# State-space layer: the gated output of groups 0 to 6 is transposed by DMA as two 16-bit planes and reassembled when it is split for the output projection

A Trainium2 kernel in Tile, reviewed for correctness before it was run.

## The reference

~~~python
import math
import jax
import jax.numpy as jnp
from jax import lax
import numpy as np
D_MODEL = 2048
BATCH = 1
SEQ = 256
DEPTH = 2
N_MIXERS = 3
ROPE_THETA = 500000.0
ROPE_FRACTION = 4
Q_BLOCK = 128
NORM_EPS = 1e-6
ADA_CHUNKS = 6
FFN_HIDDEN = -(-8 * D_MODEL // (3 * 256)) * 256
DA_HEADS = D_MODEL // 128
DA_QK_DIM = 64
DA_V_DIM = 2 * DA_QK_DIM
DA_Q_COLS = DA_HEADS * 2 * DA_QK_DIM
DA_IN = 2 * DA_Q_COLS + DA_HEADS * DA_V_DIM
SSD_INNER = 2 * D_MODEL
SSD_HEAD_DIM = 64
SSD_HEADS = SSD_INNER // SSD_HEAD_DIM
SSD_GROUPS = 8
SSD_HPG = SSD_HEADS // SSD_GROUPS
SSD_STATE = 128
SSD_CONV = 4
SSD_CHUNK = 128
SSD_CONV_DIM = SSD_INNER + 2 * SSD_GROUPS * SSD_STATE
SSD_IN = SSD_INNER + SSD_CONV_DIM + SSD_HEADS
SA_HEADS = D_MODEL // 128
SA_KV_HEADS = 4
SA_HEAD_DIM = 128
SA_REP = SA_HEADS // SA_KV_HEADS
IDX_HEADS = 16
IDX_DIM = 64
TOPK_MAX = 256
SA_IN = SA_HEADS * SA_HEAD_DIM + 2 * SA_KV_HEADS * SA_HEAD_DIM + IDX_HEADS * IDX_DIM + IDX_DIM + IDX_HEADS
kernel_name = 'hybrid_diffattn_ssd_dsa_block'
def rms_norm(x, g):
    xf = x.astype(jnp.float32)
    y = xf * lax.rsqrt(jnp.mean(xf * xf, axis=-1, keepdims=True) + NORM_EPS)
    return (y * g.astype(jnp.float32)).astype(x.dtype)
def partial_rope(x, positions):
    head_dim = x.shape[-1]
    rot = head_dim // ROPE_FRACTION
    half = rot // 2
    inv_freq = jnp.power(jnp.float32(ROPE_THETA), -jnp.arange(half, dtype=jnp.float32) / half)
    ang = positions.astype(jnp.float32)[..., None] * inv_freq
    ang = ang.reshape(ang.shape[:2] + (1,) * (x.ndim - 3) + (half,))
    cos = jnp.cos(ang).astype(x.dtype)
    sin = jnp.sin(ang).astype(x.dtype)
    x1, x2, rest = x[..., :half], x[..., half:rot], x[..., rot:]
    return jnp.concatenate([x1 * cos - x2 * sin, x2 * cos + x1 * sin, rest], axis=-1)
def to_blocks(t, n_blocks, block):
    return jnp.moveaxis(t.reshape((t.shape[0], n_blocks, block) + t.shape[2:]), 1, 0)
def from_blocks(t):
    t = jnp.moveaxis(t, 0, 1)
    return t.reshape((t.shape[0], t.shape[1] * t.shape[2]) + t.shape[3:])
def diff_attention(h, positions, w_in, w_out, q_norm_g, k_norm_g, lq1, lk1, lq2, lk2, subln_g, lambda_init):
    bsz, seq, _ = h.shape
    proj = h @ w_in
    q, k, v = jnp.split(proj, [DA_Q_COLS, 2 * DA_Q_COLS], axis=-1)
    q = partial_rope(rms_norm(q.reshape(bsz, seq, DA_HEADS, 2, DA_QK_DIM), q_norm_g), positions)
    k = partial_rope(rms_norm(k.reshape(bsz, seq, DA_HEADS, 2, DA_QK_DIM), k_norm_g), positions)
    v = v.reshape(bsz, seq, DA_HEADS, DA_V_DIM)
    lam = (jnp.exp(jnp.sum(lq1.astype(jnp.float32) * lk1.astype(jnp.float32)))
           - jnp.exp(jnp.sum(lq2.astype(jnp.float32) * lk2.astype(jnp.float32))) + lambda_init)
    scale = DA_QK_DIM ** -0.5
    nb = seq // Q_BLOCK
    k_pos = jnp.arange(seq)
    def block(args):
        qb, start = args
        q_pos = start + jnp.arange(Q_BLOCK)
        s = jnp.einsum('bqhcd,bkhcd->bhcqk', qb, k).astype(jnp.float32) * scale
        s = jnp.where(k_pos[None, :] <= q_pos[:, None], s, -jnp.inf)
        p = jax.nn.softmax(s, axis=-1)
        a = p[:, :, 0] - lam * p[:, :, 1]
        return jnp.einsum('bhqk,bkhd->bqhd', a.astype(v.dtype), v)
    o = from_blocks(lax.map(block, (to_blocks(q, nb, Q_BLOCK), jnp.arange(nb) * Q_BLOCK)))
    o = rms_norm(o, subln_g) * (1.0 - lambda_init)
    return o.reshape(bsz, seq, DA_HEADS * DA_V_DIM) @ w_out
def ssd_chunked_scan(xs, dt, a, bm, cm):
    bsz, seq = xs.shape[:2]
    nc = seq // SSD_CHUNK
    causal = jnp.tril(jnp.ones((SSD_CHUNK, SSD_CHUNK), dtype=bool))
    def step(state, inp):
        xc, dtc, bc, cc = inp
        acum = jnp.cumsum(dtc * a, axis=1)
        seg = acum[:, :, None] - acum[:, None, :]
        decay = jnp.exp(jnp.where(causal[None, :, :, None, None], seg, -jnp.inf))
        xdt = xc * dtc[..., None]
        cb = jnp.einsum('btgn,bsgn->btsg', cc, bc)
        y_intra = jnp.einsum('btsg,btsgh,bsghp->btghp', cb, decay, xdt)
        y_inter = jnp.einsum('btgn,bghpn->btghp', cc, state) * jnp.exp(acum)[..., None]
        to_end = jnp.exp(acum[:, -1:] - acum)
        new_state = (state * jnp.exp(acum[:, -1])[..., None, None]
                     + jnp.einsum('bsgh,bsghp,bsgn->bghpn', to_end, xdt, bc))
        return new_state, y_intra + y_inter
    state0 = jnp.zeros((bsz, SSD_GROUPS, SSD_HPG, SSD_HEAD_DIM, SSD_STATE), jnp.float32)
    inputs = (to_blocks(xs, nc, SSD_CHUNK), to_blocks(dt, nc, SSD_CHUNK),
              to_blocks(bm, nc, SSD_CHUNK), to_blocks(cm, nc, SSD_CHUNK))
    _, ys = lax.scan(step, state0, inputs)
    return from_blocks(ys)
def mamba2_ssd(h, w_in, conv_w, conv_b, dt_bias, a_log, d_skip, norm_g, w_out):
    bsz, seq, _ = h.shape
    proj = h @ w_in
    z, xbc, dt = jnp.split(proj, [SSD_INNER, SSD_INNER + SSD_CONV_DIM], axis=-1)
    xbc = lax.conv_general_dilated(xbc, conv_w[:, None, :].astype(xbc.dtype), window_strides=(1,),
                                   padding=[(SSD_CONV - 1, 0)], dimension_numbers=('NWC', 'WIO', 'NWC'),
                                   feature_group_count=SSD_CONV_DIM) + conv_b
    xbc = jax.nn.silu(xbc)
    xs, bm, cm = jnp.split(xbc, [SSD_INNER, SSD_INNER + SSD_GROUPS * SSD_STATE], axis=-1)
    xs = xs.reshape(bsz, seq, SSD_GROUPS, SSD_HPG, SSD_HEAD_DIM).astype(jnp.float32)
    bm = bm.reshape(bsz, seq, SSD_GROUPS, SSD_STATE).astype(jnp.float32)
    cm = cm.reshape(bsz, seq, SSD_GROUPS, SSD_STATE).astype(jnp.float32)
    dt = jax.nn.softplus(dt.astype(jnp.float32) + dt_bias.astype(jnp.float32))
    dt = dt.reshape(bsz, seq, SSD_GROUPS, SSD_HPG)
    a = -jnp.exp(a_log.astype(jnp.float32)).reshape(SSD_GROUPS, SSD_HPG)
    y = ssd_chunked_scan(xs, dt, a, bm, cm)
    y = y + d_skip.astype(jnp.float32).reshape(SSD_GROUPS, SSD_HPG)[:, :, None] * xs
    y = y.reshape(bsz, seq, SSD_GROUPS, SSD_HPG * SSD_HEAD_DIM).astype(h.dtype)
    y = y * jax.nn.silu(z).reshape(bsz, seq, SSD_GROUPS, SSD_HPG * SSD_HEAD_DIM)
    y = rms_norm(y, norm_g.reshape(SSD_GROUPS, SSD_HPG * SSD_HEAD_DIM))
    return y.reshape(bsz, seq, SSD_INNER) @ w_out
def dsa_attention(h, positions, w_in, w_out, q_norm_g, k_norm_g, idx_k_norm_g):
    bsz, seq, _ = h.shape
    proj = h @ w_in
    o1 = SA_HEADS * SA_HEAD_DIM
    o2 = o1 + SA_KV_HEADS * SA_HEAD_DIM
    o3 = o2 + SA_KV_HEADS * SA_HEAD_DIM
    o4 = o3 + IDX_HEADS * IDX_DIM
    o5 = o4 + IDX_DIM
    q, k, v, qi, ki, wi = jnp.split(proj, [o1, o2, o3, o4, o5], axis=-1)
    q = partial_rope(rms_norm(q.reshape(bsz, seq, SA_HEADS, SA_HEAD_DIM), q_norm_g), positions)
    q = q.reshape(bsz, seq, SA_KV_HEADS, SA_REP, SA_HEAD_DIM)
    k = partial_rope(rms_norm(k.reshape(bsz, seq, SA_KV_HEADS, SA_HEAD_DIM), k_norm_g), positions)
    v = v.reshape(bsz, seq, SA_KV_HEADS, SA_HEAD_DIM)
    qi = partial_rope(qi.reshape(bsz, seq, IDX_HEADS, IDX_DIM), positions)
    ki = partial_rope(rms_norm(ki, idx_k_norm_g), positions)
    wi = wi * (IDX_HEADS ** -0.5)
    k_sel = min(TOPK_MAX, seq // 4)
    nb = seq // Q_BLOCK
    k_pos = jnp.arange(seq)
    b_idx = jnp.arange(bsz)[:, None, None]
    def block(args):
        qb, qib, wib, start = args
        q_pos = start + jnp.arange(Q_BLOCK)
        rel = jax.nn.relu(jnp.einsum('bqhd,bkd->bqhk', qib, ki).astype(jnp.float32) * IDX_DIM ** -0.5)
        score = jnp.einsum('bqh,bqhk->bqk', wib.astype(jnp.float32), rel)
        score = jnp.where((k_pos[None, :] <= q_pos[:, None])[None], score, -jnp.inf)
        _, idx = lax.top_k(score, k_sel)
        ks = k[b_idx, idx]
        vs = v[b_idx, idx]
        s = jnp.einsum('bqgrd,bqkgd->bqgrk', qb, ks).astype(jnp.float32) * SA_HEAD_DIM ** -0.5
        valid = idx <= q_pos[None, :, None]
        s = jnp.where(valid[:, :, None, None, :], s, -jnp.inf)
        p = jax.nn.softmax(s, axis=-1)
        return jnp.einsum('bqgrk,bqkgd->bqgrd', p.astype(vs.dtype), vs)
    o = lax.map(block, (to_blocks(q, nb, Q_BLOCK), to_blocks(qi, nb, Q_BLOCK),
                        to_blocks(wi, nb, Q_BLOCK), jnp.arange(nb) * Q_BLOCK))
    o = from_blocks(o).reshape(bsz, seq, SA_HEADS * SA_HEAD_DIM)
    return o @ w_out
def swiglu(h, w_gate_up, w_down):
    g, u = jnp.split(h @ w_gate_up, 2, axis=-1)
    return (jax.nn.silu(g) * u) @ w_down
def setup_inputs(seed: int = 0) -> dict:
    key = jax.random.key(seed)
    ks = list(jax.random.split(key, 40))
    n_a, n_b, n_c = (len(range(m, DEPTH, N_MIXERS)) for m in range(N_MIXERS))
    def nrm(k, shape, scale):
        return jax.random.normal(k, shape, jnp.float32) * scale
    def gain(k, shape):
        return 1.0 + nrm(k, shape, 0.1)
    dt0 = jnp.exp(jax.random.uniform(ks[24], (n_b, SSD_HEADS), jnp.float32,
                                     minval=math.log(1e-3), maxval=math.log(1e-1)))
    return {
        'x': nrm(ks[0], (BATCH, SEQ, D_MODEL), 1.0),
        'c': nrm(ks[1], (BATCH, D_MODEL), 1.0),
        'positions': (jax.random.randint(ks[2], (BATCH, 1), 0, 1024, dtype=jnp.int32)
                      + jnp.arange(SEQ, dtype=jnp.int32)[None, :]),
        'norm1_g': gain(ks[3], (DEPTH, D_MODEL)),
        'norm2_g': gain(ks[4], (DEPTH, D_MODEL)),
        'ada_w': nrm(ks[5], (DEPTH, D_MODEL, ADA_CHUNKS * D_MODEL), 0.3 * D_MODEL ** -0.5),
        'ada_b': nrm(ks[6], (DEPTH, ADA_CHUNKS * D_MODEL), 0.02),
        'ffn_w_gate_up': nrm(ks[7], (DEPTH, D_MODEL, 2 * FFN_HIDDEN), D_MODEL ** -0.5),
        'ffn_w_down': nrm(ks[8], (DEPTH, FFN_HIDDEN, D_MODEL), FFN_HIDDEN ** -0.5),
        'da_w_in': nrm(ks[9], (n_a, D_MODEL, DA_IN), D_MODEL ** -0.5),
        'da_w_out': nrm(ks[10], (n_a, DA_HEADS * DA_V_DIM, D_MODEL), (DA_HEADS * DA_V_DIM) ** -0.5),
        'da_q_norm_g': gain(ks[11], (n_a, DA_QK_DIM)),
        'da_k_norm_g': gain(ks[12], (n_a, DA_QK_DIM)),
        'da_lambda_q1': nrm(ks[13], (n_a, DA_QK_DIM), 0.1),
        'da_lambda_k1': nrm(ks[14], (n_a, DA_QK_DIM), 0.1),
        'da_lambda_q2': nrm(ks[15], (n_a, DA_QK_DIM), 0.1),
        'da_lambda_k2': nrm(ks[16], (n_a, DA_QK_DIM), 0.1),
        'da_subln_g': gain(ks[17], (n_a, DA_V_DIM)),
        'ssd_w_in': nrm(ks[18], (n_b, D_MODEL, SSD_IN), D_MODEL ** -0.5),
        'ssd_conv_w': nrm(ks[19], (n_b, SSD_CONV, SSD_CONV_DIM), SSD_CONV ** -0.5),
        'ssd_conv_b': nrm(ks[20], (n_b, SSD_CONV_DIM), 0.02),
        'ssd_dt_bias': dt0 + jnp.log(-jnp.expm1(-dt0)),
        'ssd_a_log': jnp.log(jax.random.uniform(ks[21], (n_b, SSD_HEADS), jnp.float32, minval=1.0, maxval=16.0)),
        'ssd_d_skip': gain(ks[22], (n_b, SSD_HEADS)),
        'ssd_norm_g': gain(ks[23], (n_b, SSD_INNER)),
        'ssd_w_out': nrm(ks[25], (n_b, SSD_INNER, D_MODEL), SSD_INNER ** -0.5),
        'sa_w_in': nrm(ks[26], (n_c, D_MODEL, SA_IN), D_MODEL ** -0.5),
        'sa_w_out': nrm(ks[27], (n_c, SA_HEADS * SA_HEAD_DIM, D_MODEL), (SA_HEADS * SA_HEAD_DIM) ** -0.5),
        'sa_q_norm_g': gain(ks[28], (n_c, SA_HEAD_DIM)),
        'sa_k_norm_g': gain(ks[29], (n_c, SA_HEAD_DIM)),
        'sa_idx_k_norm_g': gain(ks[30], (n_c, IDX_DIM)),
    }
def reference(x, c, positions, norm1_g, norm2_g, ada_w, ada_b, ffn_w_gate_up, ffn_w_down,
              da_w_in, da_w_out, da_q_norm_g, da_k_norm_g, da_lambda_q1, da_lambda_k1,
              da_lambda_q2, da_lambda_k2, da_subln_g,
              ssd_w_in, ssd_conv_w, ssd_conv_b, ssd_dt_bias, ssd_a_log, ssd_d_skip, ssd_norm_g, ssd_w_out,
              sa_w_in, sa_w_out, sa_q_norm_g, sa_k_norm_g, sa_idx_k_norm_g):
    c_act = jax.nn.silu(c)
    for i in range(DEPTH):
        kind, j = i % N_MIXERS, i // N_MIXERS
        ada = c_act @ ada_w[i] + ada_b[i]
        shift1, scale1, gate1, shift2, scale2, gate2 = jnp.split(ada[:, None, :], ADA_CHUNKS, axis=-1)
        h = rms_norm(x, norm1_g[i]) * (1.0 + scale1) + shift1
        if kind == 0:
            lambda_init = 0.8 - 0.6 * math.exp(-0.3 * i)
            m = diff_attention(h, positions, da_w_in[j], da_w_out[j], da_q_norm_g[j], da_k_norm_g[j],
                               da_lambda_q1[j], da_lambda_k1[j], da_lambda_q2[j], da_lambda_k2[j],
                               da_subln_g[j], lambda_init)
        elif kind == 1:
            m = mamba2_ssd(h, ssd_w_in[j], ssd_conv_w[j], ssd_conv_b[j], ssd_dt_bias[j], ssd_a_log[j],
                           ssd_d_skip[j], ssd_norm_g[j], ssd_w_out[j])
        else:
            m = dsa_attention(h, positions, sa_w_in[j], sa_w_out[j], sa_q_norm_g[j], sa_k_norm_g[j],
                              sa_idx_k_norm_g[j])
        x = x + gate1 * m
        h = rms_norm(x, norm2_g[i]) * (1.0 + scale2) + shift2
        x = x + gate2 * swiglu(h, ffn_w_gate_up[i], ffn_w_down[i])
    return x
_drawn_inputs = setup_inputs
def setup_inputs(seed=0):
    import zlib
    import numpy as np
    out = dict(_drawn_inputs(seed))
    spreads = {}
    factors = {'da_q_norm_g': 5.763,
     'da_k_norm_g': 6.43,
     'da_lambda_q1': 8.0,
     'da_lambda_k1': 8.0,
     'da_lambda_q2': 8.0,
     'da_lambda_k2': 8.0,
     'da_subln_g': 3.822,
     'ssd_conv_b': 8.0,
     'ssd_d_skip': 5.788,
     'ssd_norm_g': 3.023}
    for name, (base, spread) in spreads.items():
        noise = np.random.default_rng([zlib.crc32(name.encode()), seed]).standard_normal(out[name].shape)
        drawn = base * np.exp(spread * noise) if base else spread * noise
        out[name] = jnp.asarray(drawn.astype(out[name].dtype))
    for name, factor in factors.items():
        out[name] = (out[name] * factor).astype(out[name].dtype)
    return out
~~~

## The kernel before

This version passed the check below.

Parts that the change does not touch are left out, as marked.

~~~python
import math
from collections import deque
from contextlib import ExitStack
import concourse.bass as bass
import concourse.tile as tile
from concourse import mybir
from concourse.bass_isa import ReduceOp
from concourse.masks import make_identity
from concourse._compat import with_exitstack
F32 = mybir.dt.float32
F32R = mybir.dt.float32r
BF16 = mybir.dt.bfloat16
I32 = mybir.dt.int32
U16 = mybir.dt.uint16
AF = mybir.ActivationFunctionType
ALU = mybir.AluOpType
AX = mybir.AxisListType
PSUM = bass.MemoryType.PSUM
D = 2048
T = 256
F = 5632
EPS = 1e-6
NEG = -1.0e30
INV_FREQ = [1.0, 0.1939227432012558, 0.03760603070259094, 0.007292664609849453,
            0.0014142135623842478, 0.00027424818836152554, 5.3182957344688475e-05,
            1.0313385246263351e-05]
LAMBDA_INIT = 0.8 - 0.6 * math.exp(-0.3 * 0)
RAW_BUFS = 7
W_BUFS = 4
RIPE = 1
PACE = 4
EPI = 3
ADA_UNITS = 140
PIECES = {
# ... lines 35 to 41 left out
GRANULES = [(0, 256), (256, 256), (512, 512), (1024, 512), (1536, 512)]
COLUMN_GRANULES = (1, 2, 3, 4)
LAG = 2
# ... lines 45 to 87 left out
def block_kernel(ctx: ExitStack, tc: tile.TileContext, x, c, positions, norm1_g, norm2_g, ada_w, ada_b,
# ... lines 89 to 114 left out
    const = ctx.enter_context(tc.tile_pool(name="const", bufs=1))
    rawp = ctx.enter_context(tc.tile_pool(name="rawp", bufs=RAW_BUFS))
    wp = ctx.enter_context(tc.tile_pool(name="wp", bufs=W_BUFS))
    actp = ctx.enter_context(tc.tile_pool(name="actp", bufs=4))
    rowp = ctx.enter_context(tc.tile_pool(name="rowp", bufs=1))
    t2 = ctx.enter_context(tc.tile_pool(name="t2", bufs=4))
    sm = ctx.enter_context(tc.tile_pool(name="sm", bufs=16))
    psum = ctx.enter_context(tc.tile_pool(name="psum", bufs=4, space=PSUM))
    ctx.enter_context(tc.manual_schedule())
    def bank(tag):
        return psum.tile([128, 512], F32, tag=tag, name=tag, bufs={"mm": 4, "wk": 3, "po": 1}[tag])
    def tmp(name="tmp"):
        return t2.tile([128, 512], F32, tag="t2", name=name)
    def small(n, name="sm"):
        return sm.tile([128, 8], F32, tag="sm", name=name)[:, :n]
    def small128(name):
        return t2.tile([128, 512], F32, tag="t2", name=name)[:, :128]
# ... lines 132 to 203 left out
    def pop():
# ... lines 205 to 208 left out
        if waiting["u"] <= 1:
            low_parts()
        done = fn()
        waiting[kind] -= 1 if done is None else done
        if kind == "u":
            tick()
# ... lines 215 to 220 left out
    def split_unit(w, row, col, n, p=wp):
        raw = rawp.tile([128, 2, 512], F32, tag="raw", name="raw")
        load["dma"] += 1270.0
        sp.dma_start(raw.rearrange("p a n -> p (a n)")[:, :2 * n], w.unit(row, col, n))
        raw = raw.rearrange("p a n -> p (a n)")[:, :2 * n].rearrange("p (a n) -> p a n", n=n)
        wh = p.tile([128, 2, 512], F32R, tag="wh", name="wh", bufs=W_BUFS)
        wl = p.tile([128, 2, 512], F32R, tag="wl", name="wl", bufs=W_BUFS)
        act.copy(wh[:, :, :n], raw)
        low_parts()
        lagging.append(lambda: dve.tensor_tensor(wl[:, :, :n], raw, wh[:, :, :n].bitcast(F32),
                                                 op=ALU.subtract))
        return wh, wl
# ... lines 233 to 241 left out
    def load_raw(ap):
        raw = rawp.tile([128, 2, 512], F32, tag="raw", name="raw").rearrange("p a n -> p (a n)")
        sp.dma_start(raw, ap)
        return raw
    def push_raw(ap, fn):
        while len(stream) > 3:
            stream.popleft()[1]()
        raw = load_raw(ap)
        stream.append([LAG, lambda: fn(raw)])
    def products(ps, hl, half, w, n, first, last):
        h, l = hl
        wh, wl = w
        for a in range(2):
# ... lines 255 to 257 left out
            pe.matmul(ps[:, :n], l[:, k, :], wh[:, a, :n], start=False, stop=last and a == 1)
    def feature_products(bk, hl, half, w, n, first, last):
        h, l = hl
        wh, wl = w
        for a in range(2):
# ... lines 263 to 301 left out
    def act_tiles():
        return (actp.tile([128, 4, 256], F32R, tag="ah", name="ah"),
                actp.tile([128, 4, 256], F32R, tag="al", name="al"))
    def blocks(hl):
        return [tuple(t[:, :, b * 128:(b + 1) * 128] for t in hl) for b in range(2)]
    def split_act(parts):
        h, l = act_tiles()
        for at, src in parts:
            act.copy(at(h), src)
            dve.tensor_tensor(at(l), src, at(h).bitcast(F32), op=ALU.subtract)
        return blocks((h, l))
    ident = const.tile([128, 128], F32, name="ident")
# ... lines 314 to 329 left out
    gcols = const.tile([128, 65], F32, name="gcols")
    bias_cols = [const.tile([128, 64], F32, name=f"bias{l}") for l in range(2)]
    bias_rows = ada_b.rearrange("l (v k p) -> l v k p", v=6, p=128)
    crows = rowp.tile([16, 128], F32, tag="acc", name="crows", bufs=2)
    sp.dma_start(crows, c.rearrange("o (k p) -> (o k) p", p=128))
    cols0 = Columns([
# ... lines 336 to 339 left out
                    actp.tile([128, 8, 128], F32, tag="ah", name="stage"), act)
    xt = [const.tile([128, D], F32, name=f"x_{b}") for b in range(2)]
    xq = [[xt[b][:, q * 512:(q + 1) * 512] for q in range(4)] for b in range(2)]
    ones = const.tile([128, 1], F32, name="ones")
    pool.memset(ones, 1.0)
    neghalf = const.tile([128, 16], F32, name="neghalf")
# ... lines 346 to 349 left out
    subc = const.tile([128, 1], F32, name="subc")
# ... lines 351 to 355 left out
    ssq = [[const.tile([128, 4], F32, name=f"ssq_{l}_{b}") for b in range(2)] for l in range(2)]
    def square_sum(src, dst):
        j = tmp("junk")
        act.activation(j, src, AF.Square, accum_out=dst)
    mods = {}
    def ada_job(layer, vec, finish, gate=False):
        st = {}
        last = 16 if gate else 15
        def unit(hf, k):
            def run():
                col = vec * D + hf * 1024
                raw = rawp.tile([128, 2, 512], F32, tag="raw", name="raw")
                rv = raw.rearrange("p a n -> p (a n)")
                load["dma"] += 1270.0
                if k == 16:
# ... lines 371 to 373 left out
                def use():
                    if k == 0:
                        st["acc"] = rowp.tile([128, 1024], F32, tag="acc", name="acc", bufs=2)
# ... lines 377 to 398 left out
    def col_jobs(layer, vec, key, g=None):
        t = mods["T" if g is None else "S", key] = const.tile([128, 16], F32, name=f"col{vec}{key}")
        st = {}
        def unit(kt, hf):
            def run():
                rv = rawp.tile([128, 2, 512], F32, tag="raw", name="raw").rearrange("p a n -> p (a n)")
# ... lines 405 to 415 left out
    def fin_gate(key):
        def f(acc, hf):
            if hf == 0:
                mods["G", key] = rowp.tile([128, D], F32, tag="gate", name="gate")
# ... lines 420 to 424 left out
    class Norm:
# ... lines 426 to 433 left out
        def scaled(self, b, q, on_dve=False):
            xn = tmp("xn")
            if on_dve:
                dve.tensor_scalar(xn, xq[b][q], self.r[b], None, op0=ALU.mult)
# ... lines 438 to 445 left out
        def finish(self, b, q, on_act=False, later=False):
            ps = self.ps.pop((b, q))
            hm = tmp("hm")
            if q not in self.whole:
                self.whole[q] = act_tiles()
# ... lines 451 to 462 left out
            for a in range(2):
                k2 = slice(2 * a, 2 * a + 2)
                act.copy(h[:, k2, :], hm3[:, k2, :])
            def low():
                for a in range(2):
# ... lines 468 to 485 left out
    def cross(end, norm, w, col, n, bk, leave):
        resid, xs = end["resid"], end["xs"]
        def first(b, q, halves=(0, 1)):
            for i in halves:
                products(bk()[b], norm.h[q][b], i, xs[2 * q + i], n, q == 0 and i == 0, False)
        flush()
# ... lines 492 to 540 left out
    def residual(ps, b, ch, gate, par, final=False, late=0):
        t = tmp("res")
        dve.tensor_tensor(t, ps, gate[:, ch * 512:(ch + 1) * 512], op=ALU.mult)
        dve.tensor_tensor(xq[b][ch], xq[b][ch], t, op=ALU.add)
# ... lines 545 to 559 left out
    dc = ph.enter_context(tc.tile_pool(name="dc", bufs=1))
    op_ = ph.enter_context(tc.tile_pool(name="op", bufs=8))
    pha = ExitStack()
    dp = pha.enter_context(tc.tile_pool(name="dp", bufs=1))
    for b in range(2):
        sp.dma_start(xt[b], x[0, b * 128:(b + 1) * 128, :])
    wide = rowp.tile([128, D], F32, tag="gate", name="junk")
# ... lines 567 to 574 left out
    cT = const.tile([128, 16], F32, name="cT")
    act.activation(cT, ps[:, :16], AF.Silu)
    cT32 = dp.tile([128, 512], F32, name="cT32").rearrange("p (k m) -> p k m", m=32)
    dve.tensor_copy(cT32, cT[:, :, None].to_broadcast([128, 16, 32]))
    row_scale(1)
    c32m = dp.tile([128, 128], F32, name="c32m")
    pool.memset(c32m, 1.0 / 32.0)
    gate0 = mods["G", "m0"] = rowp.tile([128, D], F32, tag="gate", name="gate")
    posi = dc.tile([128, 2], I32, name="posi")
    pool.dma_start(posi, positions.rearrange("o (b t) -> t (o b)", t=128))
    gbs, gcol = {}, {}
    for nm, g in (("q", q_g), ("k", k_g)):
        gbs[nm] = dc.tile([128, 16], F32, name=f"gb{nm}")
        pool.dma_start(gbs[nm], bcast(g[0], 16))
        gcol[nm] = dc.tile([128, 1], F32, name=f"gc{nm}")
        for cc in range(2):
            pool.dma_start(gcol[nm][64 * cc:64 * cc + 64, :], g[0].rearrange("(d o) -> d o", o=1))
    lv = dp.tile([128, 512], F32, tag="on", name="lv", bufs=1)[:, :256].rearrange("p (i d) -> p i d", d=64)
    for i, v in enumerate((lq1, lk1, lq2, lk2)):
        pool.dma_start(lv[:, i, :], bcast(v[0], 64))
    ls = dc.tile([128, 2], F32, name="ls")
    def rotary_tables():
        posf = dc.tile([128, 2], F32, name="posf")
        pool.tensor_copy(posf, posi)
        ang = dc.tile([128, 2, 8], F32, name="ang")
        for i in range(8):
            pool.tensor_scalar(ang[:, :, i], posf, INV_FREQ[i], None, op0=ALU.mult)
        lm = tmp("lm")[:, :128].rearrange("p (i d) -> p i d", i=2)
        dve.tensor_tensor(lm, lv[:, 0:4:2, :], lv[:, 1:4:2, :], op=ALU.mult)
        dve.tensor_reduce(ls, lm, axis=AX.X, op=ALU.add)
        yield
        parts = two_pi_parts()
        As = {nm: dc.tile([128, 2, 16], F32, name=f"A{nm}") for nm in "qk"}
        prod = As["q"][:, :, 0:8]
        trig = []
        for name, off in (("sin", 0.0), ("cos", 0.25)):
            t = dc.tile([128, 2, 8], F32, name=name)
            kk = dc.tile([128, 2, 8], F32, name=name + "k")
            kh = dc.tile([128, 2, 8], F32, name=name + "h")
# ... lines 614 to 641 left out
        for nm, sc in (("q", 0.125), ("k", 1.0)):
            gb, gc = gbs[nm], gcol[nm]
            A = As[nm]
            Bt = dc.tile([128, 2, 16], F32, name=f"B{nm}")
            g1 = gb[:, None, 0:8].to_broadcast([128, 2, 8])
            g2 = gb[:, None, 8:16].to_broadcast([128, 2, 8])
            pool.tensor_tensor(A[:, :, 0:8], cos, g1, op=ALU.mult)
            pool.tensor_tensor(A[:, :, 8:16], cos, g2, op=ALU.mult)
# ... lines 650 to 659 left out
    nlam = dc.tile([128, 1], F32, name="nlam")
    negm = []
    for qb in range(2):
        m = dc.tile([128, 512], BF16, name=f"negm{qb}")
# ... lines 664 to 669 left out
    identb = dc.tile([128, 128], BF16, name="identb")
    dve.tensor_copy(identb, ident)
    S0 = const.tile([128, 16], F32, name="S0")
    T0 = const.tile([128, 16], F32, name="T0")
    xT = [dp.tile([128, 4, 256], F32, tag=t, name=f"x{t}", bufs=2) for t in ("qT", "qT", "kT", "kT")]
    whole, hq = {}, {}
    def turn_x(q, b):
        xn = tmp("xn")
        dve.tensor_scalar(xn, xq[b][q], rx[b], None, op0=ALU.mult)
        yield
        ps = bank("wk")
        for i in range(4):
            pe.transpose(ps[:, i * 128:(i + 1) * 128], xn[:, i * 128:(i + 1) * 128], ident)
        act.copy(xT[q][:, :, b * 128:(b + 1) * 128], ps.rearrange("p (k t) -> p k t", k=4))
    def modulate(gi):
        f, n = GRANULES[gi]
        hms = []
        for k in range(f // 128, (f + n) // 128, 2):
            q, half = k // 4, k % 4 // 2
            if q not in whole:
                whole[q] = act_tiles()
                hq[q] = blocks(whole[q])
            hm = tmp("hm").rearrange("p (k t) -> p k t", k=2)
            hms.append((k // 2, whole[q], slice(2 * half, 2 * half + 2), hm))
            for i in range(2):
# ... lines 695 to 697 left out
        for _, (h, l), k2, hm in hms:
            act.copy(h[:, k2, :], hm)
        yield
        for at, (h, l), k2, hm in hms:
# ... lines 702 to 707 left out
    def sums_of(vec, f, n, tag):
        st, items = {}, []
        def use(raw, sub, u):
            if sub == 0 and u == 0:
                st["ps"] = bank(tag)
            o = sub * 256
            for a in range(4):
                k = 4 * u + a
                pe.matmul(st["ps"][32 * a:32 * a + 32, o:o + 256], cT32[:, k, :], raw[:, a * 256:(a + 1) * 256],
                          start=(u == 0), stop=(u == 3), tile_position=(0, 32 * a), skip_group_check=True)
            if u == 3 and o + 256 == n:
                st["sb"] = tmp("adasb")
                act.copy(st["sb"][:, :n], st["ps"][:, :n])
        for sub in range(n // 256):
            for u in range(4):
                items.append((item(vec, f + 256 * sub, u), lambda raw, sub=sub, u=u: use(raw, sub, u)))
        return st, items
    def granule(gi):
# ... lines 726 to 729 left out
        for vec in range(2):
            if vec and gi in COLUMN_GRANULES:
                st = {}
                items = [(col_item(0, 1, kt, hf), lambda raw, kt=kt, hf=hf, st=st: col_sum(st, raw, 0, 1, kt, hf, S0))
                         for kt in range(f // 128, (f + n) // 128) for hf in range(2)]
                def finish():
# ... lines 736 to 760 left out
    def gate_sum():
# ... lines 762 to 765 left out
        ps = bank("mm")
        for u, raw in enumerate(raws):
            for a in range(8):
                k, g = 8 * u + a, a % 4
                pe.matmul(ps[32 * g:32 * g + 32, 0:128], cT32[:, k, :], raw[:, a * 128:(a + 1) * 128],
                          start=(k < 4), stop=(k >= 12), tile_position=(0, 32 * g), skip_group_check=True)
        sb = small128("gsum")
        act.copy(sb, ps[:, 0:128])
        def steps():
            yield
# ... lines 776 to 785 left out
    def epilogue(nm, dst, n, src):
# ... lines 787 to 789 left out
        for b in range(2):
            sq = tmp("sq")
            act.activation(sq, src[b], AF.Square)
            sqs.append(sq)
# ... lines 794 to 802 left out
        if nm == "k":
            yield
            for b in range(2):
                dve.tensor_tensor(q3[b], q3[b], rs[b][:, :, None].to_broadcast([128, 8, 64]), op=ALU.mult)
            yield
        rts = []
        for b in range(2):
            rt = dp.tile([128, 8, 16], F32, tag="rt", name="rt", bufs=2)
            pool.tensor_tensor(rt[:, :, 0:8], q3[b][:, :, 8:16],
                               Bt[:, b, None, 0:8].to_broadcast([128, 8, 8]), op=ALU.mult)
            pool.tensor_tensor(rt[:, :, 8:16], q3[b][:, :, 0:8],
                               Bt[:, b, None, 8:16].to_broadcast([128, 8, 8]), op=ALU.mult)
            rts.append(rt)
        yield
        for b in range(2):
            dve.tensor_tensor(q3[b][:, :, 0:16], q3[b][:, :, 0:16],
                              A[:, b, None, :].to_broadcast([128, 8, 16]), op=ALU.mult)
            dve.tensor_tensor(q3[b][:, :, 0:16], q3[b][:, :, 0:16], rts[b], op=ALU.add)
        yield
# ... lines 822 to 832 left out
    def complete(n):
# ... lines 834 to 837 left out
        def steps():
# ... lines 839 to 841 left out
            dst = dp.tile([128, 4, 256], F32, tag=f"{nm}T", name=f"{nm}T", bufs=2)
# ... lines 843 to 848 left out
    def attend(hg, qb, heads):
# ... lines 850 to 902 left out
        a = e[0]
        act.copy(a, p3)
        give("wk")
        yield
# ... lines 907 to 924 left out
        yield
        sq = tmp("osq")
        ss = small(4, "oss")
        for h in range(4):
# ... lines 929 to 937 left out
        on = dp.tile([128, 512], F32, tag="on", name="on", bufs=1)
# ... lines 939 to 950 left out
        oh = op_.tile([128, 4, 128], F32R, tag="oh", name="oh")
        ol = op_.tile([128, 4, 128], F32R, tag="ol", name="ol")
# ... lines 953 to 960 left out
    rq = [[dc.tile([128, 8], F32, name=f"rq{hg}_{b}") for b in range(2)] for hg in range(4)]
    hold = {}
    def put_aside(n, bk):
        hg, i = keys[n]
        fresh = n not in part
        if fresh:
            tag = ("oh", "ol", "v")[i]
            part[n] = [(dp if i == 2 else op_).tile([128, 4, 128], F32, tag=tag, name=f"part{tag}",
                                                    bufs=8).rearrange("p a n -> p (a n)") for b in range(2)]
        for b in range(2):
            if fresh:
                act.copy(part[n][b], bk[b])
            else:
                dve.tensor_tensor(part[n][b], part[n][b], bk[b], op=ALU.add)
# ... lines 975 to 988 left out
    A, B = 6, 12
# ... lines 990 to 1005 left out
    for i, (it, _) in enumerate(first):
        raws.append(wp.tile([128, 2, 512], F32, tag=("wh", "wl")[i % 2], name="piece",
                            bufs=W_BUFS).rearrange("p a n -> p (a n)"))
        sp.dma_start(raws[i], it[0])
    def spread_c(i):
        cB.append(rowp.tile([128, 1024], F32, tag="acc", name="cB", bufs=2))
        for j in range(2):
            ps = bank("mm")
            for a in range(4):
                k = 8 * i + 4 * j + a
                pe.matmul(ps[:, a * 128:(a + 1) * 128], cT[:, k:k + 1].to_broadcast([128, 128]), ident,
                          start=True, stop=True)
            act.copy(cB[i][:, j * 512:(j + 1) * 512], ps)
    for _ in turn_x(0, 0):
        pass
# ... lines 1021 to 1084 left out
    def keep_sum():
        for b in range(2):
            act.copy(aside[b], bks[0]()[b])
    def read_x(b, qs):
        for q in qs:
# ... lines 1090 to 1100 left out
    def attention_over():
# ... lines 1102 to 1106 left out
        end["xp"] = phx.enter_context(tc.tile_pool(name="xp0", bufs=1))
# ... lines 1108 to 1141 left out
    def ffn(layer, end, first_jobs, final):
# ... lines 1143 to 1147 left out
        def enter():
# ... lines 1149 to 1151 left out
            st["low"] = low.enter_context(tc.tile_pool(name=f"low{layer}", bufs=1))
            st["top"] = top.enter_context(tc.tile_pool(name=f"top{layer}", bufs=1))
# ... lines 1154 to 1156 left out
        def gate_done(bk, sg):
            for b in range(2):
                t = tmp("sg")
                act.activation(t, bk()[b], AF.Silu)
                sg.append(t)
        def up_done(j, bk, sg):
            for b in range(2):
                dve.tensor_tensor(sg[b], sg[b], bk()[b], op=ALU.mult)
            def by_dma():
                yield
                t = st["top" if j < 6 else "low"].tile([128, 8, 256], U16, name=f"aT_{j}")
                for b in range(2):
                    halves = st["low"].tile([128, 1024], U16, tag="halves", name="halves", bufs=2)
                    act.copy(halves.rearrange("p (h n) -> p h n", h=2),
                             sg[b].bitcast(U16).rearrange("p (n h) -> p h n", h=2))
                    yield
                    act.dma_start_transpose(t[:, :, b * 128:(b + 1) * 128], halves)
                    yield
                aT.append(t)
            def rest():
                yield
                t = st["top" if j < 6 else "low"].tile([128, 4, 256], F32, name=f"aT_{j}")
                for b in range(2):
                    ps = bank("wk")
                    for i in range(4):
                        pe.transpose(ps[:, i * 128:(i + 1) * 128], sg[b][:, i * 128:(i + 1) * 128], ident)
                    act.copy(t[:, :, b * 128:(b + 1) * 128], ps.rearrange("p (k t) -> p k t", k=4))
                aT.append(t)
            active.append(by_dma() if layer else rest())
        hl = {}
        def words(j, a):
            if layer == 0:
                return aT[j][:, 2 * a:2 * a + 2, :]
            w = st["low"].tile([128, 512], F32, tag="word", name="word", bufs=2)
            act.copy(w.bitcast(U16).rearrange("p (k t h) -> p h k t", k=2, h=2),
                     aT[j].rearrange("p (h k) t -> p h k t", h=2)[:, :, 2 * a:2 * a + 2, :])
            return w.rearrange("p (k t) -> p k t", k=2)
        def split(j):
            hl[j] = split_act([(lambda t, a=a: t[:, 2 * a:2 * a + 2, :], words(j, a)) for a in range(2)])
        for j in range(11):
            sg = []
# ... lines 1198 to 1213 left out
        def free_top():
            top.close()
            if not final:
                phx = ExitStack()
                nxt["xp"] = phx.enter_context(tc.tile_pool(name=f"xp{layer + 1}", bufs=1))
# ... lines 1219 to 1223 left out
        for j, ch in order:
            if (j, ch) == (0, 2):
                call(flush_steps)
            if not final and (j, ch) in ((9, 0), (9, 1), (9, 2), (10, 0)):
                ahead_unit(nxt, ch if j == 9 else 3)
            push_k4(bks[ch], lambda j=j: hl[j], wdn, j * 512, ch * 512, 512, j == 0, j == 10, j >= 9 and ch == 3)
            if ch == 0 and j < 10:
                call(lambda j=j: split(j + 1))
# ... lines 1232 to 1246 left out
    H = {}
    def ssd_consts():
        const2 = ctx.enter_context(tc.tile_pool(name="const2", bufs=1))
        for nm, n in (("cw0", 96), ("cw1", 96), ("cb", 80), ("dsk", 64), ("aneg", 64), ("dtb", 64)):
            H[nm] = const2.tile([128, n], F32, name=nm)
    def ssd_load():
        cwv = conv_w[0].rearrange("w (k p) -> (w k) p", p=128)
        H["cols"] = Columns([(H["cw0"], [cwv[0:96]]), (H["cw1"], [cwv[96:192]]),
                             (H["cb"], [conv_b[0].rearrange("(k p) -> k p", p=128),
                                        ssd_ng[0].rearrange("(k p) -> k p", p=128)])],
                            rawp.tile([128, 8, 128], F32, tag="raw", name="stage"), pool)
# ... lines 1258 to 1274 left out
    S = {}
    norm = Norm(0, mods["S", "m1"], mods["T", "m1"])
    acd = tc.dram_tile([64, 256], F32, name="acd")
    def enter():
        end["leave"]()
        S["y0"] = ph.enter_context(tc.tile_pool(name="y0", bufs=1))
        sd = phd.enter_context(tc.tile_pool(name="sd", bufs=1, side="right"))
        S["cb"] = sd.tile([128, 8, 384], F32, name="cb")
        for nm in ("dt", "acum"):
            S[nm] = sd.tile([128, 2, 64], F32, name=nm)
        for nm in ("toend", "eac1"):
            S[nm] = sd.tile([128, 64], F32, name=nm)
        S["gp"] = phd.enter_context(tc.tile_pool(name="gp", bufs=1, side="right"))
        bp = S["bp"] = phb.enter_context(tc.tile_pool(name="bp", bufs=1, side="right"))
        S["all1"] = bp.tile([128, 128], F32, name="all1")
        pool.memset(S["all1"], 1.0)
        tri = S["tri"] = bp.tile([128, 128], F32, name="tri")
# ... lines 1292 to 1294 left out
        S["bc"] = bp.tile([128, 16, 256], F32, name="bc")
# ... lines 1296 to 1301 left out
    def conv_tile(src, d, ct):
        act.activation(d, src, AF.Identity, bias=H["cb"][:, ct:ct + 1], scale=tap(3, ct))
        for j in range(3):
            m = 3 - j
# ... lines 1306 to 1312 left out
    def conv_tokens(banks, n, dst, cts):
        for b in range(2):
            act.copy(dst[:, :, b * 128:(b + 1) * 128], banks[b][:, :n * 128].rearrange("p (k c) -> p k c", k=n))
        yield
        def transposes(p):
# ... lines 1318 to 1336 left out
    def step_sizes(ps):
        bp, dt, acum = S["bp"], S["dt"], S["acum"]
        xr, e, z, z2, s = [bp.tile([128, 2, 64], F32, name=f"dt_{i}") for i in range(5)]
# ... lines 1340 to 1359 left out
        dve.scalar_tensor_tensor(dt, xr, 0.0, s, op0=ALU.max, op1=ALU.add)
        dve.tensor_tensor(z, dt, H["aneg"][:, None, :].to_broadcast([128, 2, 64]), op=ALU.mult)
        yield
        yield from take("wk")
# ... lines 1364 to 1379 left out
        at = bp.tile([64, 256], F32, name="at")
# ... lines 1381 to 1384 left out
    def state_products():
        bc, cb, tri = S["bc"], S["cb"], S["tri"]
        for g in range(8):
            yield from take("wk")
            ps = bank("wk")
            pe.matmul(ps[:, 0:256], bc[:, g, 0:128], bc[:, 8 + g, :], start=True, stop=True)
            pe.matmul(ps[:, 256:384], bc[:, g, 128:256], bc[:, 8 + g, 128:256], start=True, stop=True)
            if g % 2:
                yield
            dve.tensor_tensor(cb[:, g, 0:128], ps[:, 0:128], tri, op=ALU.mult)
            act.copy(cb[:, g, 128:256], ps[:, 128:256])
            dve.tensor_tensor(cb[:, g, 256:384], ps[:, 256:384], tri, op=ALU.mult)
            give("wk")
        yield
        phb.close()
        S["y1"] = ph.enter_context(tc.tile_pool(name="y1", bufs=1))
        S["gq"] = phq.enter_context(tc.tile_pool(name="gq", bufs=1, side="right"))
        load_decay(0)
        yield
    def hb(ap):
        return ap[:, :, None].to_broadcast([128, 8, 64])
    def h3(ap):
        return ap.rearrange("p (h d) -> p h d", d=64)
    def x_steps(g, banks):
        gp, h0 = S["gp"], 8 * g
        xc = gp.tile([128, 4, 256], F32, tag="xc", name="xc")
        yield from conv_features(banks, 4, xc, 4 * g)
        for b in range(2):
            yield from take("wk")
            ps = bank("wk")
            for i in range(4):
                pe.transpose(ps[:, i * 128:(i + 1) * 128], xc[:, i, b * 128:(b + 1) * 128], ident)
            yield
            if b == 0:
                while g and ("done", g - 1) not in S:
                    yield
                xdt = S["xdt", g] = gp.tile([128, 2, 512], F32, tag="xdt", name="xdt")
                xsd = S["xsd", g] = gp.tile([128, 2, 512], F32, tag="xsd", name="xsd")
            dve.tensor_tensor(h3(xdt[:, b, :]), h3(ps), hb(S["dt"][:, b, h0:h0 + 8]), op=ALU.mult)
            dve.tensor_tensor(h3(xsd[:, b, :]), h3(ps), hb(H["dsk"][:, h0:h0 + 8]), op=ALU.mult)
            give("wk")
    def load_decay(g):
        abc = S["abc", g] = S["gq"].tile([128, 8, 256], F32, tag="abc", name="abc")
        sp.dma_start(abc, bass.AP(tensor=acd.tensor, offset=acd.offset + 8 * g * 256,
                                  ap=[[0, 128], [256, 8], [1, 256]]))
    def y_steps(g, banks):
        h0 = 8 * g
        while ("abc", g) not in S:
            yield
        sz = S["gq"].tile([128, 2, 512], F32, tag="sz", name="sz")
        for b in range(2):
            act.activation(sz[:, b, :], banks[b], AF.Silu)
        yield
        abc, acum, cb = S["abc", g], S["acum"], S["cb"]
        dec = [abc[:, :, b * 128:(b + 1) * 128] for b in range(2)]
        for b in range(2):
            for h in range(8):
                act.activation(dec[b][:, h, :], dec[b][:, h, :], AF.Relu, bias=acum[:, b, h0 + h:h0 + h + 1],
                               scale=-1.0)
                if h % 4 == 3:
                    yield
        def masked(b):
            cbd = cb[:, g, 0:128] if b == 0 else cb[:, g, 256:384]
            dve.tensor_tensor(dec[b], dec[b], cbd[:, None, :].to_broadcast([128, 8, 128]), op=ALU.mult)
        def intra(b):
            py = bank("wk")
            for h in range(8):
                pe.matmul(py[:, h * 64:(h + 1) * 64], dec[b][:, h, :], xdt[:, b, h * 64:(h + 1) * 64],
                          start=True, stop=True)
            return py
        act.activation(dec[0], dec[0], AF.Exp, scale=-1.0)
        yield
        act.activation(dec[1], dec[1], AF.Exp, scale=-1.0)
        masked(0)
        yield
        masked(1)
        yield
        while xg[g] in active:
            yield
        xdt, xsd = S["xdt", g], S["xsd", g]
        yield from take("wk")
        py0 = intra(0)
        xe = tmp("xe")
        dve.tensor_tensor(h3(xe), h3(xdt[:, 0, :]), hb(S["toend"][:, h0:h0 + 8]), op=ALU.mult)
        yield
        yield from take("wk")
        py1 = intra(1)
        y = [xsd[:, b, :] for b in range(2)]
        dve.tensor_tensor(y[0], py0, y[0], op=ALU.add)
        give("wk")
        yield
        yield from take("po")
        pi = bank("po")
        pe.matmul(pi, cb[:, g, 128:256], xe, start=True, stop=True)
        dve.tensor_tensor(y[0], y[0], sz[:, 0, :], op=ALU.mult)
        dve.tensor_tensor(y[1], py1, y[1], op=ALU.add)
        give("wk")
        yield
        ss = [small(1, "yss") for _ in range(2)]
        square_sum(y[0], ss[0])
        yi = tmp("yi")
        dve.tensor_tensor(h3(yi), h3(pi), hb(S["eac1"][:, h0:h0 + 8]), op=ALU.mult)
        dve.tensor_tensor(y[1], y[1], yi, op=ALU.add)
        give("po")
        yield
        if g < 7:
            load_decay(g + 1)
        r = [rstd_of(ss[0], 1, 512, "yr")]
        dve.tensor_tensor(y[1], y[1], sz[:, 1, :], op=ALU.mult)
        yield
        square_sum(y[1], ss[1])
        dve.tensor_scalar(y[0], y[0], r[0], None, op0=ALU.mult)
        yield
        r.append(rstd_of(ss[1], 1, 512, "yr"))
        yT = S["yT", g] = S["y0" if g < 4 else "y1"].tile([128, 2, 4, 128], F32, name=f"yT{g}")
        for b in range(2):
            yield from take("wk")
            ps = bank("wk")
            for i in range(4):
                pe.transpose(ps[:, i * 128:(i + 1) * 128], y[b][:, i * 128:(i + 1) * 128], ident)
            if b:
                S["done", g] = True
            yield
            dve.tensor_tensor(yT[:, b], ps.rearrange("p (k t) -> p k t", k=4),
                              H["cb"][:, 48 + 4 * g:52 + 4 * g, None].to_broadcast([128, 4, 128]), op=ALU.mult)
            give("wk")
            if b == 0:
                dve.tensor_scalar(y[1], y[1], r[1], None, op0=ALU.mult)
                yield
    xg, yg = {}, {}
    wi = ssd_in[0]
    for col, n in ((9856, 448), (8192, 512), (8704, 384), (9088, 384), (9472, 384)):
        bk = Banks()
        if n == 448:
            cross(end, norm, wi, col, n, bk, enter)
        else:
            norm.push(wi, col, n, bk, True)
        def take_bc(bk=bk, n=n, col=col):
            nt = 3 if n == 448 else n // 128
            t0 = (col - 8192) // 128
            gens = [(conv_tokens if n == 448 else conv_features)(bk(), nt, S["bc"][:, t0:t0 + nt, :], 32 + t0)]
            if n == 448:
                gens.append(step_sizes(bk()))
            if col == 9472:
                last = gens[0]
                def then():
                    yield from last
                    yield from state_products()
                gens = [then()]
            for g in gens:
                start(g)
        call(take_bc)
    hl = {}
    def split(cp, g):
        if g == 7 and cp == 0:
            flush_steps()
        hl[cp, g] = split_act([(lambda t, b=b: t[:, :, b * 128:(b + 1) * 128], S["yT", g][:, b]) for b in range(2)])
    call(lambda: ada.update(rate=len(jobs) / ADA_UNITS))
    for g in range(8):
        bk = Banks()
        norm.push(wi, 4096 + g * 512, 512, bk, True)
        def take_x(g=g, bk=bk):
            if g:
                step_until(xg[g - 1])
            xg[g] = start(x_steps(g, bk()))
        call(take_x)
        bk = Banks()
        norm.push(wi, g * 512, 512, bk, after=(lambda: split(0, 0)) if g == 7 else None)
        def take_z(g=g, bk=bk):
            yg[g] = start(y_steps(g, bk()))
        call(take_z)
    wo = ssd_out[0]
    nxt = {"next": (ffn_gu[1], 0, 512)}
    def free_work():
        phq.close()
        phd.close()
        phx = ExitStack()
        nxt["xp"] = phx.enter_context(tc.tile_pool(name="xp_s", bufs=1))
        nxt["leave"] = lambda: (phx.close(), ph.close())
    order = [(g, ch) for g in range(8) for ch in (0, 1)] + [(g, ch) for g in range(6) for ch in (2, 3)]
    order += [(6, 2), (7, 2), (6, 3), (7, 3)]
    bks = [Banks(t) for t in (("mm", "mm"), ("mm", "mm"), ("wk", "wk"), ("wk", "po"))]
    seen = []
    for g, ch in order:
        cp = ch // 2
        if (cp, g) not in seen:
            seen.append((cp, g))
    splits = iter(seen)
    next(splits)
    done = 1
    for g, ch in order:
        cp = ch // 2
        if seen.index((cp, g)) == done - 1 and done < 16:
            call(lambda: split(*next(splits)))
            done += 1
        if (g, ch) == (1, 2):
            call(free_work)
        if g >= 4 and g < 6 and ch >= 2:
            ahead_unit(nxt, 2 * (g - 4) + ch - 2)
        push_k4(bks[ch], lambda cp=cp, g=g: hl[cp, g], wo, g * 512, ch * 512, 512, g == 0, g == 7, g >= 6 and ch == 3)
        if g == 7 and ch < 3:
            if ch == 0:
                call(flush_jobs)
            call(lambda ch=ch: residuals(bks[ch], ch, "m1", 1))
    nxt["resid"] = lambda b: residuals(bks[3], 3, "m1", 1, blocks=(b,))
    end = nxt
    if upto == "ssd":
        dump(end)
        return
    ffn(1, end, lambda: None, True)
_INS = ['x', 'c', 'positions', 'norm1_g', 'norm2_g', 'ada_w', 'ada_b', 'ada_m', 'ada_t', 'ffn_w_gate_up', 'ffn_w_down',
        'da_w_in', 'da_w_out', 'da_q_norm_g', 'da_k_norm_g', 'da_lambda_q1', 'da_lambda_k1',
        'da_lambda_q2', 'da_lambda_k2', 'da_subln_g', 'ssd_w_in', 'ssd_conv_w', 'ssd_conv_b',
        'ssd_dt_bias', 'ssd_a_log', 'ssd_d_skip', 'ssd_norm_g', 'ssd_w_out']
def kernel(**inputs):
    import numpy as _np
    import concourse.bacc as _bacc
    from concourse.bass_utils import run_bass_kernel_spmd as _run
    nc = _bacc.Bacc("TRN2", target_bir_lowering=False, num_devices=1)
    arrays, args = {}, []
    for name in _INS:
        if name == "ada_m":
            a = lay_mods(inputs["ada_w"][0])
        elif name == "ada_t":
            a = lay_cols(inputs["ada_w"])
        elif name in PIECES:
            a = lay(inputs[name], name)
        else:
            a = _np.ascontiguousarray(inputs[name])
        arrays[f"in_{name}"] = a
        args.append(nc.dram_tensor(f"in_{name}", a.shape, mybir.dt.from_np(a.dtype), kind="ExternalInput").ap())
    o = nc.dram_tensor("out_0", (1, T, D), F32, kind="ExternalOutput").ap()
    with tile.TileContext(nc) as tc:
        block_kernel(tc, *args, o)
    r = _run(nc, [arrays], core_ids=[0])
    return r.results[0]["out_0"]
~~~

## The change

The transpose of the gated state-space output moves off TensorE and the "wk" PSUM banks for the first seven groups. Each fp32 block is separated into low and high 16-bit halves by ScalarE, the halves go through the crossbar DMA transpose on the ScalarE queue, and the result stays in SBUF as sixteen-bit planes of the same size as the old fp32 tile. When the output projection needs a group, `gated` interleaves the planes back into fp32 words and applies the norm gain, just before the high/low split. Group 7, whose result is wanted at once, keeps the TensorE route.

~~~diff
--- before.py
+++ after.py
@@ -1495,9 +1495,25 @@
         square_sum(y[1], ss[1])
         dve.tensor_scalar(y[0], y[0], r[0], None, op0=ALU.mult)
         yield
         r.append(rstd_of(ss[1], 1, 512, "yr"))
-        yT = S["yT", g] = S["y0" if g < 4 else "y1"].tile([128, 2, 4, 128], F32, name=f"yT{g}")
+        yp = S["y0" if g < 4 else "y1"]
+        if g < 7:
+            planes = S["yT", g] = yp.tile([128, 2, 8, 128], U16, name=f"yT{g}")
+            both = rawp.tile([128, 2, 512], F32, tag="raw", name="halves")
+            for b in range(2):
+                halves = both[:, b, :].bitcast(U16)
+                act.copy(halves.rearrange("p (h n) -> p h n", h=2),
+                         y[b].bitcast(U16).rearrange("p (n h) -> p h n", h=2))
+                if b:
+                    S["done", g] = True
+                yield
+                act.dma_start_transpose(planes[:, b], halves)
+                if b == 0:
+                    dve.tensor_scalar(y[1], y[1], r[1], None, op0=ALU.mult)
+                    yield
+            return
+        yT = S["yT", g] = yp.tile([128, 2, 4, 128], F32, name=f"yT{g}")
         for b in range(2):
             yield from take("wk")
             ps = bank("wk")
             for i in range(4):
@@ -1534,12 +1550,21 @@
             for g in gens:
                 start(g)
         call(take_bc)
     hl = {}
+    def gated(g, b):
+        if g == 7:
+            return S["yT", g][:, b]
+        w = tmp("word")
+        act.copy(w.bitcast(U16).rearrange("p (k t h) -> p h k t", k=4, h=2),
+                 S["yT", g][:, b].rearrange("p (h k) t -> p h k t", h=2))
+        w = w.rearrange("p (k t) -> p k t", k=4)
+        dve.tensor_tensor(w, w, H["cb"][:, 48 + 4 * g:52 + 4 * g, None].to_broadcast([128, 4, 128]), op=ALU.mult)
+        return w
     def split(cp, g):
         if g == 7 and cp == 0:
             flush_steps()
-        hl[cp, g] = split_act([(lambda t, b=b: t[:, :, b * 128:(b + 1) * 128], S["yT", g][:, b]) for b in range(2)])
+        hl[cp, g] = split_act([(lambda t, b=b: t[:, :, b * 128:(b + 1) * 128], gated(g, b)) for b in range(2)])
     call(lambda: ada.update(rate=len(jobs) / ADA_UNITS))
     for g in range(8):
         bk = Banks()
         norm.push(wi, 4096 + g * 512, 512, bk, True)
~~~

## The check

The check is the build for the chip, then a run in the instruction-level simulator with its race detector on. The run must end, and the outputs must be finite and agree with the reference within bounds. The ways it can end:

A. it passes
B. a data race: two accesses to the same memory (SBUF, PSUM or DRAM) that nothing orders, a PSUM bank conflict among them
C. a semaphore race: a wait that different increments can meet, or an increment or clear that is not ordered with a wait and can change what the wait sees
D. deadlock or hang: instructions wait on each other for ever, whether the build finds the cycle, the simulator stops, or the run times out
E. NaN or inf turns up in an output or on the way
F. wrong values: finite, but they differ from the reference by more than the check allows
G. a read of memory that was never written or still holds another tile's data, or an access out of bounds
H. the build refuses the kernel: no space, an operand or instruction that the hardware rules do not allow, or a check of the builder such as low-precision accumulation
I. the chip stops the program with an error

## The review, before the run

**Layout.** The halves are written as `"p (h n) -> p h n"` from `"p (n h) -> p h n"`, so column `h*512 + n` holds half `h` of element `n`. The transpose into `planes[:, b]`, shape [128, 8, 128], gives plane `kk = 4h + k`, row `p`, column `t`, which is `y[t, 128k + p]`. `gated` reads `"p (h k) t -> p h k t"` and writes `"p (k t h) -> p h k t"` with k=4, h=2, t=128. That is 4·128·2 = 1024 halves, which exactly fills a [128, 512] fp32 tile. The word at `(k, t)` is the element the PE transpose produced. Layer 1 of the FFN already uses this idiom in `by_dma` and `words`.

**Numerics.** Even if a ScalarE copy of uint16 passed through fp32, 65535 would be exact there. The gain is the same slice, `H["cb"][:, 48 + 4 * g:52 + 4 * g, None]`. It is applied to the temporary `w` and not to the planes, so the second use (cp=1) does not scale twice. `const2` is entered on `ctx`, so `H["cb"]` outlives `free_work`.

**Transpose rules.** The dtype is 2 bytes, there are 128 partitions, and the offsets are b·2048 bytes on both sides. Both ends are in SBUF. The Trainium skill's DMA page says that transposes in flight on two streams corrupt each other. Every transpose shown is issued from `act`, so there is one stream.

**Order on `y` (the `xsd` tile).** `S["done", g] = True` follows the `act.copy` for b=1, the last emitted read of `y[1]`. `y[0]` was read one trip earlier, and the last `xdt` read is earlier still. `x_steps(g+1)` takes the single-buffer `xdt`/`xsd` only after that flag. `y[1]` is scaled by `r[1]` after the first transpose and before its own copy, as before.

**Order on the planes.** Tile makes the `act.copy` in `gated` wait for the transposes, provided they were emitted first. The new tail has the same plain yields as the old one and drops the `take("wk")` waits, so it cannot finish in more steps. `split(0, 6)` is called after the rest of group 7's input projection and ten `push_k4` calls. `split(0, 7)` still flushes the steps.

**Slots in `rawp` (7).** `both` is held from its first copy to the second transpose, across two yields. `split_unit` leaves about one raw in `lagging` while taking a new one, and the ada work holds its raws by `RIPE`. If the limit of four in `stream` also applies here, the count is 4 + 2 + 1 = 7, which just fits. At this phase the rate is roughly one job in four units, so fewer than 7 is likelier. Two `both` tiles cannot coexist, because the next group's tail waits for its x steps, which wait for `done`. Reuse by an SP load waits for the transpose's completion through the tile release.

**Slots in `t2` (4).** The argument list of `split_act` is built first, so two `word` tiles are live together. A y step may hold one `xe` across yields. At most one `xe` exists, because `y_steps(g+1)` needs `x_steps(g+1)` complete. `junk`, `yi` and `res` are consumed in the step that makes them, as far as shown. The total is three or four.

**Space and PSUM.** `planes` takes 2·8·128·2 = 4096 bytes per partition, the same as [2, 4, 128] fp32. Names stay distinct, one per group. For g<7 both `take("wk")` and `give("wk")` go, so the bank count stays balanced. Group 7 is unchanged.

**Views.** `both[:, b, :].bitcast(U16)` and `y[b].bitcast(U16)` change element size on a sliced view with a non-zero offset for b=1. Elsewhere the size-changing bitcast is shown only on whole tiles. The last dimension is contiguous, so the scaling of offset and steps is well defined.

**Uninitialised reads.** Each transpose reads only the half of `both` just written, and `word` is covered fully by its interleaved write.

The place that deserves the least trust is the extra `rawp` slot, since the scheduling of the ada loads is partly out of view. The bitcast of the sliced tile comes next.

A 83%, B 2%, C 1%, D 5%, E 1%, F 3%, G 2%, H 3%, I 0%.

Forecast: A

## The result

The version passed the check.

## An earlier try

An earlier version of this change deadlocked:

~~~text
DeadlockException: Deadlock detected!
Tile sz_13076 (needed by I-13077, InstActivation from kernel.py::1436) is waiting for a slot of tag 'sz' (without tag= or offset=, a tile's tag is its name) of pool 'gq' (bufs=1); all of that tag's slots are held by sz_12572.
Tile raw_13282 (needed by I-13283, InstDMACopy from kernel.py::224) is waiting for a slot of tag 'raw' (without tag= or offset=, a tile's tag is its name) of pool 'rawp' (bufs=7); all of that tag's slots are held by raw_13105, raw_13114, raw_13148, raw_13183, raw_13217, raw_13248, raw_13278.
If the tiles on a line above must be live at the same time, raise bufs= for their tag or give some of them another tag.
  line 1641, in kernel: with tile.TileContext(nc) as tc:
~~~

From that version to this one:

~~~diff
--- before.py
+++ after.py
@@ -1493,20 +1493,21 @@
         dve.tensor_tensor(y[1], y[1], sz[:, 1, :], op=ALU.mult)
         yield
         square_sum(y[1], ss[1])
         dve.tensor_scalar(y[0], y[0], r[0], None, op0=ALU.mult)
         yield
         r.append(rstd_of(ss[1], 1, 512, "yr"))
         yp = S["y0" if g < 4 else "y1"]
         if g < 7:
             planes = S["yT", g] = yp.tile([128, 2, 8, 128], U16, name=f"yT{g}")
+            both = rawp.tile([128, 2, 512], F32, tag="raw", name="halves")
             for b in range(2):
-                halves = sz[:, b, :].bitcast(U16)
+                halves = both[:, b, :].bitcast(U16)
                 act.copy(halves.rearrange("p (h n) -> p h n", h=2),
                          y[b].bitcast(U16).rearrange("p (n h) -> p h n", h=2))
                 if b:
                     S["done", g] = True
                 yield
                 act.dma_start_transpose(planes[:, b], halves)
                 if b == 0:
                     dve.tensor_scalar(y[1], y[1], r[1], None, op0=ALU.mult)
                     yield
~~~

## Which parts matter

Each of these was run through the same check:

- the change without its part at lines 1499 to 1499 (from `yT = S["yT", g] = S["y0" if g < 4 else "y1"].tile([128, 2, 4, 128], F3`) of the kernel before: was refused by the build ("AssertionError: tensor_copy free size mismatch: AP[0] has 1024 elements per partition, AP[1] has 512 elements per partition /   line 207, in pop: fn() /   line 1561, in <lambda>: norm.push(wi, g * 512, 512, bk, after=(lambda: split(0, 0)) if g == 7 else None)")
- the change without its part at lines 1541 to 1541 (from `hl[cp, g] = split_act([(lambda t, b=b: t[:, :, b * 128:(b + 1) * 128],`) of the kernel before: was refused by the build ("AssertionError: tensor_copy free size mismatch: AP[0] has 512 elements per partition, AP[1] has 1024 elements per partition /   line 207, in pop: fn() /   line 1577, in <lambda>: norm.push(wi, g * 512, 512, bk, after=(lambda: split(0, 0)) if g == 7 else None)")

## Why

**What the earlier try decides.** The only difference between the deadlocked version and the one that passed is the staging buffer. `halves = sz[:, b, :].bitcast(U16)` became `halves = both[:, b, :].bitcast(U16)`, with `both` taken from `rawp`.

Tag `sz` has one slot (`bufs=1`). `y_steps(g + 1)` passes `while ("abc", g) not in S` once `load_decay(g + 1)` has run inside `y_steps(g)`, and then emits `act.activation(sz[:, b, :], banks[b], AF.Silu)`. Counting back from line 1495, that activation is line 1436, the line the message names for the waiter, I-13077.

In code order, the holder `sz_12572` is first written before the waiter. In the earlier try its last users were the tail's `act.copy` and `act.dma_start_transpose`. These come several yields after `load_decay(g + 1)`, so the waiter can be emitted ahead of them. The waiter and those users share the ScalarE queue, which `tc.manual_schedule()` is taken here to keep in emitted order. The activation then waits for a slot that is freed only by instructions behind it.

The numbers of the holder's last users are not printed, so this order is inferred from the gate. The second line of the message fits as a consequence: all seven raws listed have numbers above 13077, and `act.copy(wh[:, :, :n], raw)` would queue behind the stuck activation.

**Why the tested version has no such cycle.** The last use of `sz` is again `dve.tensor_tensor(y[1], y[1], sz[:, 1, :], op=ALU.mult)`. It is emitted in the same step as `load_decay(g + 1)`, before the next yield. The next group's activation therefore always follows it in code order.

`both` uses a tag with seven slots. A later `sp.dma_start` that needs its slot waits for two transposes a few steps away. This would fail if so many raws were taken between the first copy and the second transpose that ScalarE work ahead of that transpose needed the blocked load. The run passed, but it does not show how many slots were spare. A smaller `RAW_BUFS` is not run.

**Reader and writer agree.** Leaving out either half was refused at `split(0, 0)`. The new reader on the old fp32 tile gives 1024 against 512 elements; the old reader on the planes gives 512 against 1024. That check compares sizes only.

The order rests on the matching patterns `"p (n h) -> p h n"` at the writer and `"p (k t h) -> p h k t"` at the reader, and the passing outputs confirm it. Swapping `h` and `k` in `"p (h k) t -> p h k t"` would keep the size and should give wrong words, possibly NaN; not run.

**The gain.** Each group is split twice, once per column pair. `gated` scales a fresh `word` tile, so the planes stay unscaled. Scaling one kept tile in place at each split would apply the gain twice; not run.

**Reuse of `xsd`.** `y` is a view of `xsd`, which the next group takes after `S["done", g] = True`. That line follows the copy for b=1, the last read of `y[1]`. Setting it before the copy, with a yield between the two, could let the next group's tile be emitted ahead of that read; not run.

**Not settled.** The spare slots in `rawp` and in `t2`, where two `word` tiles are live at once, are not shown. Neither is any gain in speed.

## On a chip

The Trainium skill's DMA page says that crossbar transposes in flight on two descriptor streams can silently corrupt each other. Every DMA transpose printed here is issued from `act`, which is one stream, but lines are left out. No run on a chip is shown, so the real transfers and their timing remain open.

## The review in hindsight

The forecast was right. The step nearest to the real danger was the slot count for the staging tile: "`both` is held from its first copy to the second transpose, across two yields", set against seven `rawp` slots. The count of yields is one short: three lie between those two instructions. The earlier try failed over a staging tile held across those same yields in a one-slot tag.

The layout trace also held. It checked the half-and-block order against the reading pattern, which the build's size check does not test. The remark that the gain is applied "to the temporary `w` and not to the planes" closed the double use.

One real gap remains. The review counted slots but did not place the instructions in the ScalarE queue. The review's 7 of 7 does not settle it, because that count rests on guesses about what is out of view: the transposes that free `both` must not sit behind ScalarE work that waits for the slot `both` holds. The same question asked of `sz`, with `load_decay(g + 1)` opening the next group before the tail, is the one the earlier try got wrong. The review put the least trust in the `rawp` slot; the earlier try's failure over a staging slot supports that, though the pass does not show how close `rawp` came.

## What to carry to other kernels

When an existing tile is given a later use, find the line that lets the next trip take its slot, and check that the new last use is still emitted before that trip's first write. With one slot, both instructions on the same in-order engine and the emitted order kept, a last use emitted after the next first write can never run. A guessed slot count is not enough; count the tiles of the tag that are live at once in the emitted order, from first write to last use, and where that exceeds `bufs` or is unsure, place the waiter and the holder's last users in the engine's queue. When a stored layout changes, the build's size check catches a reader that was not changed if the element counts differ, as here, but not a wrong order of the same size.
